# A change to a kernel

A Trainium2 kernel in raw Bass. Each change is traced through the code before it is run; then its result is given, and at the end why.

## The inputs

From the reference program:

~~~python
D_MODEL = 2048
BATCH = 1
SEQ = 256
DEPTH = 1
N_META = 16
BLOCK = 128
PAD = BLOCK - N_META
EPS = 1e-6
NEG = -1e30
FOX_HEADS = 8
FOX_HEAD_DIM = D_MODEL // 16
FOX_WIDTH = FOX_HEADS * FOX_HEAD_DIM
CONV_CH = D_MODEL // 2
CONV_K = 3
GLA_HEADS = 4
GLA_DK = D_MODEL // 16
GLA_DV = D_MODEL // 8
GLA_RANK = 16
GLA_TAU = 16.0
D_FF = D_MODEL * 11 // 4
MLP_CONV_K = 3
SPLIT_SIZES = (FOX_WIDTH, FOX_WIDTH, FOX_WIDTH, FOX_HEADS,
               CONV_CH, CONV_CH, CONV_CH,
               GLA_HEADS * GLA_DK, GLA_HEADS * GLA_DK, GLA_HEADS * GLA_DV, GLA_HEADS * GLA_DV, GLA_RANK,
               D_MODEL, D_MODEL, D_MODEL)
N_IN = sum(SPLIT_SIZES)
SPLIT_POINTS = tuple(sum(SPLIT_SIZES[:i + 1]) for i in range(len(SPLIT_SIZES) - 1))
FOX_F_START = 3 * FOX_WIDTH
kernel_name = 'hybrid_fox_shortconv_gla_block'
_drawn_inputs = setup_inputs
def setup_inputs(seed: int = 0) -> dict:
    key = jax.random.key(seed)
    ks = jax.random.split(key, 20)
    def nrm(k, shape, scale):
        return jax.random.normal(k, shape, jnp.float32) * scale
    w_in = nrm(ks[3], (DEPTH, D_MODEL, N_IN), D_MODEL ** -0.5)
    w_in = w_in.at[:, :, FOX_F_START:FOX_F_START + FOX_HEADS].multiply(0.1)
    return {
        'x': nrm(ks[0], (BATCH, SEQ, D_MODEL), 1.0),
        'meta_tokens': nrm(ks[1], (N_META, D_MODEL), 1.0),
        'norm1_g': 1.0 + nrm(ks[2], (DEPTH, D_MODEL), 0.1),
        'w_in': w_in,
        'fox_b_f': 3.0 + nrm(ks[4], (DEPTH, FOX_HEADS), 0.1),
        'gate_b': nrm(ks[5], (DEPTH, 3 * D_MODEL), 0.01),
        'conv_w': nrm(ks[6], (DEPTH, CONV_K, CONV_CH), CONV_K ** -0.5),
        'gla_w_g2': nrm(ks[7], (DEPTH, GLA_RANK, GLA_HEADS * GLA_DK), GLA_RANK ** -0.5),
        'gla_b_g': nrm(ks[8], (DEPTH, GLA_HEADS * GLA_DK), 0.1),
        'gla_norm_g': 1.0 + nrm(ks[9], (DEPTH, GLA_HEADS * GLA_DV), 0.1),
        'w_a_o': nrm(ks[10], (DEPTH, FOX_WIDTH, D_MODEL), FOX_WIDTH ** -0.5),
        'w_b_o': nrm(ks[11], (DEPTH, CONV_CH, D_MODEL), CONV_CH ** -0.5),
        'w_c_o': nrm(ks[12], (DEPTH, GLA_HEADS * GLA_DV, D_MODEL), (GLA_HEADS * GLA_DV) ** -0.5),
        'w_o': nrm(ks[13], (DEPTH, D_MODEL, D_MODEL), D_MODEL ** -0.5),
        'norm2_g': 1.0 + nrm(ks[14], (DEPTH, D_MODEL), 0.1),
        'w_up': nrm(ks[15], (DEPTH, D_MODEL, 2 * D_FF), D_MODEL ** -0.5),
        'mlp_conv_w': nrm(ks[16], (DEPTH, MLP_CONV_K, 2 * D_FF), MLP_CONV_K ** -0.5),
        'w_down': nrm(ks[17], (DEPTH, D_FF, D_MODEL), D_FF ** -0.5),
        'final_norm_g': 1.0 + nrm(ks[18], (D_MODEL,), 0.1),
    }
def setup_inputs(seed=0):
    import zlib
    import numpy as np
    out = dict(_drawn_inputs(seed))
    spreads = {}
    factors = {'fox_b_f': 50.656, 'gate_b': 24.155, 'gla_b_g': 4.522}
    for name, (base, spread) in spreads.items():
        noise = np.random.default_rng([zlib.crc32(name.encode()), seed]).standard_normal(out[name].shape)
        drawn = base * np.exp(spread * noise) if base else spread * noise
        out[name] = __import__('jax').numpy.asarray(drawn.astype(out[name].dtype))
    for name, factor in factors.items():
        out[name] = (out[name] * factor).astype(out[name].dtype)
    return out
~~~

## The kernel

This version passes the check below. Parts that the changes do not touch are left out, as marked.

~~~python
from contextlib import ExitStack
import concourse.bass as bass
from concourse import mybir
ALU = mybir.AluOpType
ACT = mybir.ActivationFunctionType
F32 = mybir.dt.float32
F32R = mybir.dt.float32r
AX_X = mybir.AxisListType.X
P = 128
EPS = 1e-6
NEG = -1e30
SLOTS = 4
LOOK = 3
KJ = 4
# ... lines 15 to 40 left out
def hybrid_layer(nc, x, meta_tokens, norm1_g, w_in, fox_b_f, gate_b, conv_w, gla_w_g2, gla_b_g,
                 gla_norm_g, w_a_o, w_b_o, w_c_o, w_o, norm2_g, w_up, mlp_conv_w, w_down,
                 final_norm_g, out):
    _, SEQ, D = x.shape
    META = meta_tokens.shape[0]
    T = META + SEQ
    KT = D // P
    FH = fox_b_f.shape[1]
    CONV_K, CH = conv_w.shape[1:]
    FW = w_a_o.shape[1]
    RANK, GK = gla_w_g2.shape[1:]
    GH = GK // P
# ... lines 53 to 59 left out
    C0 = Q0 - (CONV_K - 1)
    NC = T - C0
# ... lines 62 to 67 left out
    assert META == 2 * SB and SEQ == 2 * P and FW == CH == GV == 8 * P and DV == 2 * P and CONV_K == 3
# ... lines 69 to 81 left out
    NWC, XC = 32, 256
    BR = Phase(None, GH, [4] * 9, double=(3,))
    GT = Phase(BR, D // COLS, [4, 4, 4, 3, 3])
# ... lines 85 to 91 left out
    GT_SET = tuple(BR_SET[s] + BR.trips * BR_PER[s] for s in range(2))
# ... lines 93 to 95 left out
    with ExitStack() as ctx:
        def sem(name):
            return ctx.enter_context(nc.semaphore(name))
# ... lines 99 to 101 left out
        ps = ctx.enter_context(nc.psum_tensor("ps", [P, 8, 512], F32))
        AUX = [ps[:, 4 + b, :] for b in range(4)]
        def pset(s, n):
            return ps[:, 4:7:2, 0:n] if s == 2 else ps[:, 2 * s:2 * s + 2, 0:n]
        raw = sb("raw", [P, SLOTS, KJ * COLS])
        hi = sb("hi", [P, SLOTS, KJ * COLS], F32R)
        lo = sb("lo", [P, SLOTS, KJ * COLS], F32R)
        hT = sb("hT", [P, KT, T])
        par = sb("par", [P, 3 * KT + 3 * KT + 8 + GH])
        cvw = sb("cvw", [P, CONV_K, CH // P])
        mcw = sb("mcw", [P, CONV_K, 2 * FT])
        N2, NF, GB, GN, BG = KT, 2 * KT, 3 * KT, 6 * KT, 6 * KT + 8
        NPAR = BG + GH
        ones_r = sb("ones_r", [32 + FH, P], F32R)
        ident = sb("ident", [P, P])
# ... lines 117 to 123 left out
        g1 = sb("g1", [P, KT])
# ... lines 125 to 128 left out
        xh = sb("xh", [P, KT, T], F32R, xn_scope)
        xl = sb("xl", [P, KT, T], F32R, xn_scope)
        pro = ExitStack()
        xa = sb("xa", [P, XC], F32, pro)
        xb = sb("xb", [P, 2, D], F32, pro)
        prow = sb("prow", [P, 5, P], F32, pro)
        nw = sb("nw", [P, KT, NWC], F32, pro)
        nws = sb("nws", [P, KT, NWC], F32, pro)
        wg2 = sb("wg2", [P, GK], F32, pro)
        fsel = sb("fsel", [P, FH], F32, pro)
        msel = sb("msel", [P, META], F32, pro)
# ... lines 140 to 145 left out
        xsq = sb("xsq", [P, 2, 512], F32, pro)
        ssq = sb("ssq", [P, 9], F32, pro)
        sst = sb("sst", [P, 5, 3], F32, pro)
# ... lines 149 to 186 left out
        cc, ch = fv[:, :, 0:NC], fk[:, :, 0:NC]
# ... lines 188 to 205 left out
        mix_h = sb("mix_h", [P, KT, NQ], F32R, gtt)
        mix_l = sb("mix_l", [P, KT, NQ], F32R, gtt)
# ... lines 208 to 214 left out
        act_h = sb("act_h", [P, FT, SEQ], F32R, upt)
        act_l = sb("act_l", [P, FT, SEQ], F32R, upt)
        uu = sb("uu", [P, 2, NQ], F32, upt)
        yg = sb("yg", [P, 2, SEQ], F32, upt)
        yu = sb("yu", [P, 2, SEQ], F32, upt)
# ... lines 220 to 222 left out
        h3 = sb("h3", [P, 2, SEQ])
        hg = sb("hg", [P, 2, SEQ])
        sq3 = sb("sq3", [P, 2, SEQ])
# ... lines 226 to 228 left out
        panel_used = sem("panel_used")
        set_free = [sem("set0_free"), sem("set1_free")]
        vec = sem("vec")
        x_in = [sem(f"x_in{c}") for c in range(4)]
        xa_in, xa_ps, xa_copied, wg2_in = sem("xa_in"), sem("xa_ps"), sem("xa_copied"), sem("wg2_in")
        g1_in, g1_ps, g1_ok = sem("g1_in"), sem("g1_ps"), sem("g1_ok")
        narrow_in, narrow_ok = sem("narrow_in"), sem("narrow_ok")
        par_in = sem("par_in")
        small_in = sem("small_in")
        sp_turn = sem("sp_turn")
# ... lines 239 to 245 stand in the diff
        xg_hi, xg_lo = sem("xg_hi"), sem("xg_lo")
        narrow_ps, nrw_ready, f_abs = sem("narrow_ps"), sem("nrw_ready"), sem("f_abs")
        z_ps, z_abs, z_min, z_exp, z_log, f_log = (sem(n) for n in ("z_ps", "z_abs", "z_min", "z_exp", "z_log", "f_log"))
        gate_ready = sem("gate_ready")
# ... lines 250 to 269 left out
        def panel(buf, s):
            return buf[:, s, :].rearrange("p (j n) -> p j n", j=KJ)
# ... lines 272 to 279 left out
            return row[:, META:T].rearrange("p (c t) -> p c t", c=2)
        wi = w_in[0]
        block = ctx.enter_context(nc.Block())
        @block.sync
# ... lines 284 to 292 stand in the diff
                    sp.sem_inc(sp_turn, 1)
                s = ph.slot(q)
                sp.dma_start(panel(raw, s), w[k0 * P:(k0 + KJ) * P, bass.ds(col, COLS)].rearrange("(j p) n -> p j n", p=P)
                             ).then_inc(landed[s], 16)
            def branch_panels(i, p_, col):
                for q in range(4):
                    load(BR, i, 4 * p_ + q, wi, q * KJ, i * COLS + col)
            for i in range(BR.trips):
                for p_, col in enumerate((SC_C, SC_H, SC_B)):
                    branch_panels(i, p_, col)
                    if i + p_ == 0:
                        for at, src, rows in ((N2, norm2_g[0], KT), (NF, final_norm_g, KT),
                                              (GB, gate_b[0], 3 * KT), (GN, gla_norm_g[0], 8), (BG, gla_b_g[0], GH)):
                            sp.dma_start(prow[at:at + rows, 0, :], src.rearrange("(a b) -> a b", b=P)).then_inc(par_in, 16)
                        sp.dma_start(prow[0:CONV_K * CH // P, 1, :],
                                     conv_w[0].rearrange("k (a b) -> (k a) b", b=P)).then_inc(par_in, 16)
                        sp.dma_start(bf[:], fox_b_f[0].rearrange("(a b) -> a b", b=1)).then_inc(small_in, 16)
                        sp.wait_ge(g1_ps, 1)
                        for k in range(CONV_K):
                            sp.dma_start(prow[0:2 * FT, 2 + k, :], mlp_conv_w[0, k].rearrange("(a b) -> a b", b=P)).then_inc(par_in, 16)
                for q in range(4):
                    sp.wait_ge(lo_ready, BR.before(i, 12 + q))
                    s = BR.slot(12 + q)
                    for n, col in enumerate((GLA_Q, GLA_K)):
                        sp.dma_start(panel(raw, s)[:, :, n * P:(n + 1) * P],
                                     wi[q * KJ * P:(q + 1) * KJ * P, bass.ds(i * P + col, P)]
# ... lines 319 to 321 left out
            with sp.Fori(0, GT.trips) as i:
                for g in range(3):
                    for q in range(4):
                        load(GT, i, 4 * g + q, wi, q * KJ, i * COLS + (GATES + g * D))
                for g, w in enumerate((w_a_o, w_b_o, w_c_o)):
                    for q in range(2):
                        load(GT, i, 12 + 2 * g + q, w[0], q * KJ, i * COLS)
            with sp.Fori(0, WO.trips) as i:
                for q in range(8):
                    load(WO, i, q, w_o[0], (q % 4) * KJ, i * (2 * COLS) + (q // 4) * COLS)
            with sp.Fori(0, UP.trips) as i:
                for q in range(8):
                    load(UP, i, q, w_up[0], (q % 4) * KJ, i * COLS + (q // 4) * DFF)
            with sp.Fori(0, DN.trips) as i:
                for q in range(22):
                    load(DN, i, q, w_down[0], (q % 11) * KJ, i * (2 * COLS) + (q // 11) * COLS)
            for h in range(YP):
                for b in range(2):
                    sp.wait_ge(y_scaled, 2 * h + b + 1)
                    sp.dma_start(out[0, b * P:(b + 1) * P, h * (D // YP):(h + 1) * (D // YP)],
                                 ybuf[:, b, h * (D // YP):(h + 1) * (D // YP)]).then_inc(y_out, 16)
            sp.wait_ge(y_out, 2 * YP * 16)
        @block.gpsimd
        def _(pool):
            nc.gpsimd.memset(ident[:], 0.0).then_inc(const_set, 1)
            pool.wait_ge(const_set, 1)
            nc.gpsimd.affine_select(out=ident[:], in_=ident[:], compare_op=ALU.not_equal, fill=1.0, base=0,
# ... lines 349 to 364 left out
            for level, at in ((32, 0), (16, NA), (8, NA + 2 * P)):
                right = blocks(lmask[:, at:at + 2 * P], 2, 2 * level)[:, :, :, level:]
# ... lines 367 to 386 left out
            pool.wait_ge(g1_ok, 1)
            nc.gpsimd.tensor_tensor(nws[:], nw[:], g1[:].unsqueeze(2).broadcast_to([P, KT, NWC]), ALU.mult).then_inc(narrow_ok, 1)
        @block.scalar
        def _(act):
            def round_panel(ph, i, q):
                s = ph.slot(q)
                act.wait_ge(landed[s], ph.landed(i, q))
                act.wait_ge(panel_used, ph.before(i, q))
                nc.scalar.copy(hi[:, s, :], raw[:, s, :]).then_inc(hi_ready, 1)
# ... lines 396 to 441 stand in the diff
                        ins = nc.scalar.activation(flog[:, n * FS:(n + 1) * FS], AUX[n][0:FH, T:T + FS], ACT.Abs, bias=bf[:, 0:1])
                    ins.then_inc(f_abs, 1)
# ... lines 444 to 455 stand in the diff
            def mixers(i, q):
                if q == 0:
                    act.wait_ge(b_ready, i + 1)
                    nc.scalar.activation(bh[:], ball[:, bass.ds(i, 1), :].rearrange("p a t -> p (a t)"),
# ... lines 460 to 473 left out
                if q == 8:
                    act.wait_ge(kd_ps, i + 1)
                    nc.scalar.copy(kdtok0[:], AUX[0][0:META, 0:P])
                    nc.scalar.copy(kdtok[:], AUX[0][:, P:2 * P]).then_inc(kdtok_ready, 1)
                if q == 11:
                    act.wait_ge(gv_ps, i + 1)
                    nc.scalar.copy(gvt[:].rearrange("p c v -> p (c v)"), AUX[2][:, 0:2 * DV])
                    nc.scalar.copy(gvt0[:], AUX[3][0:META, 0:DV]).then_inc(gvt_ready, 1)
                if q == 13:
                    act.wait_ge(st0_ps, i + 1)
                    nc.scalar.copy(state[:, 0, :], AUX[3][:, 0:DV]).then_inc(st0_ready, 1)
                if q == 15:
                    act.wait_ge(go_ps, i + 1)
                    nc.scalar.activation(osq[:], ps[:, 5:8:2, Q0:T], ACT.Square)
# ... lines 488 to 491 left out
                if q == 17:
                    act.wait_ge(vt_ps, i + 1)
                    nc.scalar.copy(vtok[:].rearrange("p c h d -> p (c h d)"), AUX[2])
                    nc.scalar.copy(vtok0[:].rearrange("p h d -> p (h d)"), AUX[1][0:META, 0:2 * P]).then_inc(vtok_ready, 1)
# ... lines 496 to 498 left out
                if q == 21:
                    act.wait_ge(ctok_ps, i + 1)
                    nc.scalar.copy(ctok[:].rearrange("p b h -> p (b h)"), AUX[2][:, 0:2 * FH])
                    nc.scalar.copy(ctok0[:], AUX[2][0:QM, 2 * FH:3 * FH]).then_inc(ctok_copied, 1)
                if q in (22, 23):
                    h = q - 22
                    act.wait_ge(smax_ready, i * 2 + (h + 1))
                    for rows, a, b, t in ((P, 0, T, 0), (P, T, T + META + P, 1), (QM, T + META + P, 432, 2)):
                        ins = nc.scalar.activation(sc[0:rows, h, a:b], sc[0:rows, h, a:b], ACT.Exp,
                                                   bias=nmax[0:rows, h, t:t + 1], accum_out=psum_row[0:rows, h, t:t + 1])
# ... lines 509 to 512 left out
                if q in (26, 28):
# ... lines 514 to 517 left out
                    nc.scalar.copy(pt[:], AUX[0][:, 0:384])
                    nc.scalar.copy(pt0[:], AUX[2][0:META, 0:2 * P + QM]).then_inc(pt_copied, 1)
                if q == 27:
                    act.wait_ge(oc_full, i + 1)
                    nc.scalar.copy(bo_h[:, 2, bass.ds(i * 2, 2), :], sil[:]).then_inc(oc_hi, 1)
                if q == 30:
                    act.wait_ge(pv_ps, i * 2 + 2)
# ... lines 525 to 531 stand in the diff
                        mixers(i, q - SCQ)
                    elif i > 0:
                        mixers(i - 1, q + MXQ)
                    if q == SCQ - 1:
                        act.wait_ge(ob_full, i + 1)
                        nc.scalar.copy(bo_h[:, 1, bass.ds(i * 2, 2), :], cy).then_inc(ob_hi, 1)
            def gate_trip(i, first):
                for q in range(GT.n):
                    round_panel(GT, i, q + LOOK)
                    if first and q < SCQ:
                        mixers(BR.trips - 1, q + MXQ)
                    if first and q == 1:
                        nc.scalar.activation(warm[:], ones[:, 0:1], ACT.Sigmoid)
                    if q in (3, 7, 11):
                        g = q // 4
                        act.wait_ge(set_free[g % 2], i * 3 + (GT_SET[g % 2] + (1 + g // 2)))
                        for n in range(2):
                            ins = nc.scalar.activation(gate[:, g, n, :], gate[:, g, n, :], ACT.Sigmoid,
                                                       bias=par[:, bass.ds(i * 2 + (GB + g * KT + n), 1)])
                        ins.then_inc(gate_ready, 1)
                    if q == GT.n - 1:
                        act.wait_ge(mix_full, i + 1)
                        nc.scalar.copy(mix_h[:, bass.ds(i * 2, 2), :], mixf[:]).then_inc(mix_hi, 1)
# ... lines 555 to 557 left out
            with act.Fori(0, WO.trips) as i:
                for q in range(WO.n):
                    round_panel(WO, i, q + LOOK)
                    if q % 4 == 3:
                        pair = q // 4
                        act.wait_ge(set_free[pair], i + (WO_SET[pair] + 1))
                        nc.scalar.activation(osqm[:], hT[:, bass.ds(i * 4 + 2 * pair, 2), Q0:T], ACT.Square).then_inc(h2_squared, 1)
                        for n in range(2):
                            ins = nc.scalar.activation(xh[:, bass.ds(i * 4 + (2 * pair + n), 1), 0:NQ].rearrange("p a t -> p (a t)"),
                                                       hT[:, bass.ds(i * 4 + (2 * pair + n), 1), Q0:T].rearrange("p a t -> p (a t)"),
                                                       ACT.Copy, scale=par[:, bass.ds(i * 4 + (N2 + 2 * pair + n), 1)])
                        ins.then_inc(h2_hi, 1)
            def up_trip(i, first):
                for q in range(UP.n):
                    round_panel(UP, i, q + LOOK)
# ... lines 573 to 578 left out
                    if q == UP.n - 1:
                        act.wait_ge(act_full, i + 1)
                        nc.scalar.copy(act_h[:, bass.ds(i * 2, 2), :], yu[:]).then_inc(act_hi, 1)
# ... lines 582 to 584 left out
            def down_trip(i, last):
                for q in range(DN.n):
                    if not (last and q + LOOK >= DN.n):
                        round_panel(DN, i, q + LOOK)
                    if last and q == 2:
                        nc.scalar.activation(warm[:], ones[:, 0:1], ACT.Sqrt)
                    if q % 11 == 10:
                        pair = q // 11
                        act.wait_ge(set_free[pair], i + (DN_SET[pair] + 1))
                        nc.scalar.activation(sq3[:], h3[:], ACT.Square).then_inc(h3_squared, 1)
# ... lines 595 to 604 left out
        def _(dve):
            chain = [0, 0, 0]
            def link(ins):
                chain[2] += 1
                ins.then_inc(vec, 1)
# ... lines 610 to 620 left out
            def split_panel(ph, i, q):
                s = ph.slot(q)
                dve.wait_ge(hi_ready, ph.panel(i, q) + 1)
                nc.vector.tensor_tensor(lo[:, s, :], raw[:, s, :], hi[:, s, :].bitcast(F32),
                                        ALU.subtract).then_inc(lo_ready, 1)
# ... lines 626 to 636 left out
            def evacuate(dst, ph, i, q, st, n, a=0):
                pair_done(ph, i, q)
                r = rs1[:, a:a + n].unsqueeze(1).broadcast_to([P, 2, n])
                nc.vector.tensor_tensor(dst, pset(st, n), r, ALU.mult).then_inc(set_free[st], 1)
# ... lines 641 to 644 left out
            nc.vector.tensor_reduce(fsel[:], ident[:].rearrange("p (j r) -> p r j", r=NWC)[:, 0:FH, :], AX_X, ALU.add).then_inc(sel_ready, 1)
            nc.vector.tensor_reduce(msel[:], ident[:].rearrange("p (c m) -> p m c", m=META), AX_X, ALU.add).then_inc(sel_ready, 1)
            nc.vector.memset(sst[:], 1.0)
# ... lines 648 to 651 left out
            link(nc.vector.memset(subs(every[:])[:, :, 0:1], 1.0))
            dve.wait_ge(xa_ps, 1)
            for n in range(2):
                ins = nc.vector.tensor_copy(hT[:, n:KT:2, 0:META],
                                            ps[:, 1, n * P:(n + 1) * P].rearrange("p (c m) -> p c m", m=META))
# ... lines 657 to 689 stand in the diff
                    link(nc.vector.scalar_tensor_tensor(out=sst[:, 4, :], in0=sst[:, 4, :], scalar=-0.5, in1=sst[:, 0, :],
                                                        op0=ALU.mult, op1=ALU.mult))
                    linked(0)
                    link(nc.vector.scalar_tensor_tensor(out=sst[:, 2, :], in0=sst[:, 4, :], scalar=1.5, in1=sst[:, 2, :],
                                                        op0=ALU.add, op1=ALU.mult))
                    linked(0)
                    nc.vector.tensor_scalar(diag[:, 0:META], ident[:, 0:META], sst[:, 2, 2:3], None, ALU.mult)
# ... lines 697 to 710 stand in the diff
                        nc.vector.tensor_scalar(fmin[:, n * FS:(n + 1) * FS], AUX[n][0:FH, T:T + FS], bf[:, 0:1], 0.0, ALU.add, ALU.min)
                    for g in range(GH):
# ... lines 713 to 719 stand in the diff
                    dve.wait_ge(z_log, 1)
                    for g in range(GH):
                        for a, b in ((0, META), (META, META + P), (META + P, T)):
                            ins = nc.vector.tensor_tensor_scan(ball[:, g, a:b], zall[:, g, a:b], lall[:, g, a:b], 0.0, ALU.add, ALU.subtract)
# ... lines 724 to 728 left out
            def mixers(i, q):
# ... lines 730 to 732 left out
                if q == 14:
                    dve.wait_ge(st1_ready, i + 1)
                    link(nc.vector.memset(cst[:].bitcast(F32), 0.0))
                    for h in range(2):
                        ins = nc.vector.tensor_scalar(cneg[:, h, :], crow[:], ident[0:FH, bass.ds(i * 2 + h, 1)], -1.0,
# ... lines 738 to 759 left out
                if q == 5:
# ... lines 761 to 764 left out
                    for n, dst in ((1, kl), (0, ql)):
                        ins = nc.vector.tensor_tensor(dst[:, LV - 1, 0:META], last8, gqk[:, n, 0:META], ALU.mult)
                        if n:
                            link(ins)
                        ins = nc.vector.tensor_tensor(dst[:, :, META:T], ql[:, :, META:T],
# ... lines 770 to 867 left out
                if q == 30:
                    dve.wait_ge(oa_hi, i + 1)
                    nc.vector.tensor_tensor(bo_l[:, 0, bass.ds(i * 2, 2), :], ps[:, 5:8:2, Q0:T],
                                            bo_h[:, 0, bass.ds(i * 2, 2), :].bitcast(F32), ALU.subtract).then_inc(oa_lo, 1)
                if q == 3:
                    pair_done(BR, i, q + SCQ)
                    nc.vector.tensor_tensor(gqk[:, 1, :], ps[:, 1, 0:T], rs1[:], ALU.mult)
                    nc.vector.scalar_tensor_tensor(out=gqk[:, 0, Q0:T], in0=ps[:, 0, Q0:T], scalar=float(P) ** -0.5, in1=rs1[:, Q0:T],
                                                   op0=ALU.mult, op1=ALU.mult).then_inc(set_free[0], 1)
                if q == 19:
                    pair_done(BR, i, q + SCQ)
                    nc.vector.scalar_tensor_tensor(out=fq[:, :, Q0:T], in0=pset(0, NQ), scalar=float(P) ** -0.5,
                                                   in1=rs1[:, Q0:T].unsqueeze(1).broadcast_to([P, 2, NQ]),
                                                   op0=ALU.mult, op1=ALU.mult).then_inc(set_free[0], 1)
                if q in (7, 11, 15, 23):
# ... lines 883 to 891 stand in the diff
                    link(nc.vector.tensor_tensor(cc, cc, ch, ALU.mult))
                if q == 9:
                    linked(0)
                    for k in range(CONV_K):
                        for n in range(2):
                            tap = cvw[:, k, bass.ds(i * 2 + n, 1)]
                            if k == 0:
                                ins = nc.vector.tensor_scalar(cy[:, n, :], cc[:, n, 0:NQ], tap, None, ALU.mult)
                            else:
                                ins = nc.vector.scalar_tensor_tensor(out=cy[:, n, :], in0=cc[:, n, k:k + NQ], scalar=tap,
# ... lines 902 to 907 left out
                if q == SCQ - 1:
                    pair_done(BR, i, q)
                    nc.vector.tensor_tensor(cy, cy, pset(2, NQ), ALU.mult).then_inc(ob_full, 1)
                    dve.wait_ge(ob_hi, i + 1)
                    nc.vector.tensor_tensor(bo_l[:, 1, bass.ds(i * 2, 2), :], cy,
# ... lines 913 to 919 stand in the diff
                        mixers(i, q - SCQ)
                    elif i > 0:
                        mixers(i - 1, q + MXQ)
                    if q < SCQ:
                        conv_branch(i, q)
            straight_done()
            def gate_trip(i, first):
                if not first:
                    trip(1)
                for q in range(GT.n):
                    split_panel(GT, i, q + LOOK)
                    if first and q < SCQ:
                        mixers(BR.trips - 1, q + MXQ)
                    if q in (3, 7, 11):
                        g = q // 4
                        evacuate(gate[:, g], GT, i, q, g % 2, NQ, Q0)
# ... lines 936 to 964 left out
            with dve.Fori(0, WO.trips) as i:
                for q in range(WO.n):
                    split_panel(WO, i, q + LOOK)
                    if q % 4 == 3:
                        pair = q // 4
                        at = bass.ds(i * 4 + 2 * pair, 2)
                        pair_done(WO, i, q)
                        nc.vector.tensor_tensor(hT[:, at, Q0:T], hT[:, at, Q0:T], pset(pair, NQ), ALU.add).then_inc(set_free[pair], 1)
# ... lines 973 to 977 left out
                        for n in range(2):
                            one = bass.ds(i * 4 + (2 * pair + n), 1)
                            ins = nc.vector.scalar_tensor_tensor(
                                out=xl[:, one, 0:NQ], in0=hT[:, one, Q0:T], scalar=par[:, bass.ds(i * 4 + (N2 + 2 * pair + n), 1)],
                                in1=xh[:, one, 0:NQ].bitcast(F32), op0=ALU.mult, op1=ALU.subtract)
                        ins.then_inc(h2_lo, 1)
            def up_trip(i, first):
                trip(5)
                for q in range(UP.n):
                    split_panel(UP, i, q + LOOK)
# ... lines 988 to 1002 left out
                    if q % 4 == 3:
# ... lines 1004 to 1009 left out
                        for k in range(CONV_K):
                            for n in range(2):
                                tap = mcw[:, k, bass.ds(i * 2 + (half * FT + n), 1)]
                                if k == 0:
                                    ins = nc.vector.tensor_scalar(y[:, n, :], uu[:, n, 0:SEQ], tap, None, ALU.mult)
                                else:
                                    ins = nc.vector.scalar_tensor_tensor(out=y[:, n, :], in0=uu[:, n, k:k + SEQ], scalar=tap,
# ... lines 1017 to 1039 left out
            def down_trip(i, first, last):
                trip(1 if last else 4)
                for q in range(DN.n):
                    if not (last and q + LOOK >= DN.n):
                        split_panel(DN, i, q + LOOK)
# ... lines 1045 to 1048 left out
                    if q % 11 == 10:
                        pair = q // 11
                        pair_done(DN, i, q)
                        nc.vector.tensor_tensor(h3[:], hT[:, bass.ds(i * 4 + 2 * pair, 2), META:T], pset(pair, SEQ),
# ... lines 1053 to 1056 left out
                        for n in range(2):
                            ins = nc.vector.tensor_tensor(sqsum[:, 0:SEQ], sqsum[:, 0:SEQ], sq3[:, n, :], ALU.add)
# ... lines 1059 to 1070 left out
            link(nc.vector.tensor_scalar(tokst[:, 0, :], ps[:, 6:8, 0], 1.0 / D, EPS, ALU.mult, ALU.add))
# ... lines 1072 to 1091 left out
        def _(pe):
            def use_panel(ph, i, q, st, moving, n, first, last, skip=0):
                pe.wait_ge(lo_ready, ph.panel(i, q) + 1)
                s = ph.slot(q)
                for m in range(2):
                    a = 0 if m else skip
                    acc = pset(st, n)[:, m, a:]
                    for j in range(KJ):
# ... lines 1100 to 1103 left out
                        ins = nc.tensor.matmul(acc, w_lo, mh, start=False, stop=last and j == KJ - 1)
# ... lines 1105 to 1109 left out
            def keep_warm(n, bank):
                for _ in range(n):
                    nc.tensor.matmul(ps[:, bank, 0:P], ident[:], ident[:], start=True, stop=True)
            keep_warm(8, 3)
            pe.wait_ge(g1_in, 16)
            nc.tensor.transpose(ps[:, 2, 0:KT], prow[0:KT, 4, :], ident[0:KT, 0:KT]).then_inc(g1_ps, 1)
            pe.wait_ge(xa_in, 16)
# ... lines 1117 to 1160 stand in the diff
                    pe.wait_ge(par_ok, 1)
                    for n in range(2):
                        nc.tensor.matmul(AUX[n][0:FH, T:T + FS], fsel[:], nrw[:, n * FS:(n + 1) * FS], start=True, stop=True)
                    for g in range(GH):
                        nc.tensor.matmul(AUX[g][:, 0:T], wg2[:, g * P:(g + 1) * P], nrw[:], start=True, stop=True).then_inc(z_ps, 1)
            def gla_state_parts(i, q):
                if q == 7:
                    pe.wait_ge(kd_ready, i + 1)
                    nc.tensor.transpose(AUX[0][0:META, 0:P], kd[:, 0:META], ident[:])
                    nc.tensor.transpose(AUX[0][:, P:2 * P], kd[:, META:META + P], ident[:]).then_inc(kd_ps, 1)
                if q == 8:
                    pe.wait_ge(off_ready, i + 1)
                    for n, bank, at, skip in ((1, 1, 0, 0), (0, 1, 2 * P, 64), (2, 2, 0, 0), (3, 2, 2 * P, 0)):
                        for c in range(2):
                            tok = META + c * P
                            w = P - skip
                            nc.tensor.matmul(AUX[bank][:, at + c * w:at + (c + 1) * w], kl[:, n, tok:tok + P],
# ... lines 1178 to 1180 left out
                if q == 10:
                    pe.wait_ge(off_masked, i + 1)
                    pe.wait_ge(set_free[1], i * BR_PER[1] + (BR_SET[1] + 2))
                    for e in range(2):
                        for c in range(2):
                            nc.tensor.transpose(AUX[2][:, c * DV + e * P:c * DV + (e + 1) * P],
                                                gv[:, e, META + c * P:META + (c + 1) * P], ident[:])
                        ins = nc.tensor.transpose(AUX[3][0:META, e * P:(e + 1) * P], gv[:, e, 0:META], ident[:])
# ... lines 1189 to 1199 left out
            def gla_output(i):
# ... lines 1201 to 1203 left out
                for e in range(2):
                    o = AUX[1 + 2 * e]
                    cols = slice(e * P, (e + 1) * P)
                    ins = nc.tensor.matmul(o[:, 0:META], gvt0[:, cols], att[0:META, 0:META], start=True, stop=True)
                    for c in range(2):
                        tok = slice(META + c * P, META + (c + 1) * P)
                        nc.tensor.matmul(o[:, tok], gvt[:, c, cols], att[:, tok], start=True, stop=False)
                        ins = nc.tensor.matmul(o[:, tok], state[:, c, cols], qe[:, tok], start=False, stop=True)
                ins.then_inc(go_ps, 1)
            def fox_scores(i):
# ... lines 1214 to 1217 left out
                for h in range(2):
                    S = AUX[1 + 2 * h]
                    for at, q_at, keys in ((0, META + P, T), (T, META, META + P)):
                        nc.tensor.matmul(S[:, at:at + keys], fq[:, h, q_at:q_at + P], fk[:, h, 0:keys], start=True, stop=False)
                        nc.tensor.matmul(S[:, at:at + keys], ones_r[:], cst[:, h, 0:keys], start=False, stop=True)
                    at = T + META + P
                    nc.tensor.matmul(S[:, at:at + META], ones_r[:], cst[:, h, 0:META], start=True, stop=False)
                    nc.tensor.matmul(S[:, at:at + META], fq[:, h, Q0:Q0 + P], fk[:, h, 0:META], start=False,
                                     stop=True).then_inc(score_ps, 1)
                for c in range(2):
                    nc.tensor.transpose(AUX[2][:, c * FH:(c + 1) * FH], crow[:, META + c * P:META + (c + 1) * P],
                                        ident[0:FH, 0:FH])
                nc.tensor.transpose(AUX[2][0:QM, 2 * FH:3 * FH], crow[:, Q0:META], ident[0:FH, 0:FH]).then_inc(ctok_ps, 1)
            def fox_transposes(i, h):
# ... lines 1232 to 1237 left out
                nc.tensor.transpose(AUX[0][:, 0:P], sc[:, h, META + P:T], ident[:])
                nc.tensor.transpose(AUX[0][:, P:2 * P], sc[:, h, META:META + P], ident[:])
                nc.tensor.transpose(AUX[0][:, 2 * P:3 * P], sc[:, h, t1 + META:t1 + META + P], ident[:])
                nc.tensor.transpose(AUX[2][0:META, 0:P], sc[:, h, 0:META], ident[:])
                nc.tensor.transpose(AUX[2][0:META, P:2 * P], sc[:, h, t1:t1 + META], ident[:])
                nc.tensor.transpose(AUX[2][0:META, 2 * P:2 * P + QM], sc[0:QM, h, t1 + META + P:t1 + 2 * META + P],
                                    ident[0:QM, 0:QM]).then_inc(pt_ps, 1)
# ... lines 1245 to 1253 left out
            def mixers(i, q):
# ... lines 1255 to 1260 left out
                if q == 16:
                    pe.wait_ge(go_copied, i + 1)
                    pe.wait_ge(set_free[0], i * BR_PER[0] + (BR_SET[0] + 3))
                    for h in range(2):
                        for c in range(2):
                            nc.tensor.transpose(AUX[2][:, (2 * c + h) * P:(2 * c + h + 1) * P],
                                                fv[:, h, META + c * P:META + (c + 1) * P], ident[:])
                        ins = nc.tensor.transpose(AUX[1][0:META, h * P:(h + 1) * P], fv[:, h, 0:META], ident[:])
# ... lines 1269 to 1278 left out
            window = [(C0, NC), (C0, NC), (Q0, NQ)] + [(0, T)] * 4 + [(Q0, NQ)] * 2
            for i in range(BR.trips):
                for q in range(BR.n):
# ... lines 1282 to 1294 left out
                    use_panel(BR, i, q, st, x_window((q % 4) * KJ, a, n), n, q % 4 == 0, q % 4 == 3, Q0 if pair == 3 else 0)
# ... lines 1296 to 1301 left out
            def gate_trip(i, first):
                for q in range(GT.n):
                    if q < 12:
                        g, kq = q // 4, q % 4
                        st, before = g % 2, g // 2
                        mv = x_window(kq * KJ, Q0, NQ)
                        last = 3
                    else:
                        g, kq = (q - 12) // 2, q % 2
                        st, before = (g + 1) % 2, 1 + (g + 1) // 2
                        mv = (lambda g, k0: lambda j: (bo_h[:, g, k0 + j, :], bo_l[:, g, k0 + j, :]))(g, kq * KJ)
# ... lines 1313 to 1315 left out
                    if first and q == 12:
                        pe.wait_ge(oa_lo, BR.trips)
                    use_panel(GT, i, q, st, mv, NQ, kq == 0, kq == last)
                    if first and q < SCQ:
                        mixers(BR.trips - 1, q + MXQ)
# ... lines 1321 to 1323 left out
            with pe.Fori(0, WO.trips) as i:
                for q in range(WO.n):
# ... lines 1326 to 1329 left out
                    use_panel(WO, i, q, st, (lambda k0: lambda j: (mix_h[:, k0 + j, :], mix_l[:, k0 + j, :]))(kq * KJ),
                              NQ, kq == 0, kq == 3)
            def up_trip(i, first):
                for q in range(UP.n):
# ... lines 1334 to 1338 left out
                    use_panel(UP, i, q, st, x_window(kq * KJ, 0, NQ), NQ, kq == 0, kq == 3)
                    if first and q == 1:
                        pe.wait_ge(h2sq_sum, KT)
# ... lines 1342 to 1345 left out
            def transpose_rows(pair, count):
# ... lines 1347 to 1349 left out
                for b in range(2):
                    for n in range(2):
                        ins = nc.tensor.transpose(AUX[pair][:, b * COLS + n * P:b * COLS + (n + 1) * P],
                                                  hg[:, n, b * P:(b + 1) * P], ident[:])
                ins.then_inc(yt_ps, 1)
            def down_trip(i, first, last=False):
                for q in range(DN.n):
# ... lines 1357 to 1361 left out
                    use_panel(DN, i, q, st, (lambda k0: lambda j: (act_h[:, k0 + j, :], act_l[:, k0 + j, :]))(kq * KJ),
                              SEQ, kq == 0, kq == 10)
# ... lines 1364 to 1398 left out
~~~

## The check

Each version is built for the chip and then run in the instruction-level simulator with its race detector on. The run must end, and the outputs must be finite and agree with the reference within bounds. A version can fail by a data race, a semaphore race, a deadlock, NaN or inf, wrong values, a read of memory that it has not written, or a refusal by the build. The simulator fills memory that was never written with NaN and refuses most reads of bytes that still belong to an earlier tile. The race detector takes semaphore waits and drains, with what follows from them, as order. Queue order serves between TensorE's matmuls and transposes, except in the row-tile case below; on another engine it does not order a compute instruction's write after an earlier compute instruction's read, whatever the distance. It also counts as data races, when nothing orders them, two engines on one PSUM bank and 32-partition quadrant, reads included; two matmuls from different row tiles of one tiling mode into one bank and quadrant; and two Pool instructions in which different Q7 cores both read or both write the same 16 partitions, the cores being counted from each operand's start partition. A wait on an engine's compute instruction covers its earlier compute instructions. Most reads of SBUF or PSUM bytes last written under another tensor's name are refused, padding included.

## Change 1, to the kernel above

~~~diff
--- before.py
+++ after.py
@@ -239,7 +239,7 @@
         const_set, mask_step = sem("const_set"), sem("mask_step")
         narrow_zero = sem("narrow_zero")
         par_t, par_ok = sem("par_t"), sem("par_ok")
-        xt_ps, xt_copied, x_squared = sem("xt_ps"), sem("xt_copied"), sem("x_squared")
+        xt_ps, xt_copied, xt_copied_act, x_squared = sem("xt_ps"), sem("xt_copied"), sem("xt_copied_act"), sem("x_squared")
         msum_ps, stat_inv, stat_root, diag_ready, rs1_ps, rs1_ready = (
             sem(n) for n in ("msum_ps", "stat_inv", "stat_root", "diag_ready", "rs1_ps", "rs1_ready"))
         sel_ready = sem("sel_ready")
@@ -284,9 +284,6 @@
         def _(sp):
             sp.dma_start(prow[0:KT, 4, :], norm1_g[0].rearrange("(a b) -> a b", b=P)).then_inc(g1_in, 16)
             sp.dma_start(xa[:], meta_tokens.rearrange("m (c n) -> c m n", n=XC)).then_inc(xa_in, 16)
-            for c in range(4):
-                cols = slice(c * KJ * P, (c + 1) * KJ * P)
-                sp.dma_start(xb[:, :, cols], x[0, :, cols].rearrange("(b p) n -> p b n", p=P)).then_inc(x_in[c], 16)
             def load(ph, i, q, w, k0, col):
                 sp.wait_ge(lo_ready, ph.before(i, q))
                 if k0 == 0:
@@ -396,46 +393,56 @@
             def pair_done(ph, i, q):
                 act.wait_ge(panel_used, ph.panel(i, q) + 1)
             act.sem_inc(hi_ready, SLOTS)
+            for c in range(4):
+                cols = slice(c * KJ * P, (c + 1) * KJ * P)
+                act.dma_start(xb[:, :, cols], x[0, :, cols].rearrange("(b p) n -> p b n", p=P)).then_inc(x_in[c], 16)
             act.wait_ge(const_set, 3)
             nc.scalar.activation(warm[:], ones[:, 0:1], ACT.Sqrt)
             act.wait_ge(g1_ps, 1)
             nc.scalar.copy(g1[:], ps[:, 2, 0:KT]).then_inc(g1_ok, 1)
-            act.wait_ge(g1_ok, 1)
-            def square_input(c):
+            act.wait_ge(xa_in, 16)
+            nc.scalar.activation(xsq[:, 0, 0:XC], xa[:], ACT.Square, accum_out=ssq[:, 8:9]).then_inc(x_squared, 1)
+            def square_input(n):
+                c, b = n // 2, n % 2
                 act.wait_ge(x_in[c], 16)
-                for b in range(2):
-                    if c:
-                        act.wait_ge(x_squared, 2 * c + b - 1)
-                    nc.scalar.activation(xsq[:, b, :], xb[:, b, c * 512:(c + 1) * 512], ACT.Square,
-                                         accum_out=ssq[:, 4 * b + c:4 * b + c + 1]).then_inc(x_squared, 1)
+                act.wait_ge(x_squared, max(1, n))
+                nc.scalar.activation(xsq[:, (n + 1) % 2, :], xb[:, b, c * 512:(c + 1) * 512], ACT.Square,
+                                     accum_out=ssq[:, 4 * b + c:4 * b + c + 1]).then_inc(x_squared, 1)
             def round_input(pair):
-                act.wait_ge(xt_copied, pair + 1)
+                if pair % 2:
+                    act.wait_ge(xt_copied_act, pair // 2 + 1)
+                else:
+                    act.wait_ge(xt_copied, pair // 2 + 1)
                 for kt in (2 * pair, 2 * pair + 1):
                     ins = nc.scalar.activation(xh[:, kt, :], hT[:, kt, :], ACT.Copy, scale=g1[:, kt:kt + 1])
                 ins.then_inc(xg_hi, 1)
+            square_input(0)
+            act.wait_ge(g1_ok, 1)
+            act.wait_ge(xa_copied, 1)
             for c in range(4):
-                square_input(c)
-                if c == 0:
-                    act.wait_ge(xa_copied, 1)
+                act.wait_ge(xt_ps, 2 * c + 2)
+                nc.scalar.copy(hT[:, 4 * c + 2:4 * c + 4, META:T], ps[:, 6:8, 0:SEQ]).then_inc(xt_copied_act, 1)
                 round_input(2 * c)
                 round_input(2 * c + 1)
-                if c:
-                    round_panel(BR, 0, c - 1)
-            act.wait_ge(xa_in, 16)
-            act.wait_ge(x_squared, 7)
-            nc.scalar.activation(xsq[:, 0, 0:XC], xa[:], ACT.Square, accum_out=ssq[:, 8:9]).then_inc(x_squared, 1)
+                round_panel(BR, 0, c)
             def first_branch(q):
                 if q == 0:
+                    for n in range(1, 4):
+                        square_input(n)
+                if q == 1:
+                    for n in range(4, 8):
+                        square_input(n)
+                if q == 2:
                     act.wait_ge(stat_inv, 1)
                     nc.scalar.activation(sst[:, 2, :], sst[:, 1, :], ACT.Sqrt).then_inc(stat_root, 1)
-                if q == 2:
+                if q == 5:
                     act.wait_ge(par_t, 1)
                     nc.scalar.copy(par[:, N2:], AUX[0][:, N2:NPAR])
                     nc.scalar.copy(cvw[:].rearrange("p k a -> p (k a)"), AUX[0][:, NPAR:NPAR + NCV])
                     nc.scalar.copy(mcw[:].rearrange("p k a -> p (k a)"), AUX[0][:, NPAR + NCV:NPAR + NCV + CONV_K * 2 * FT]
                                    ).then_inc(par_ok, 1)
                     act.wait_ge(par_ok, 1)
-                if q == 5:
+                if q == 7:
                     act.wait_ge(small_in, 16)
                     act.wait_ge(z_min, 1)
                     for n in range(2):
@@ -444,12 +451,12 @@
                     for g in range(GH):
                         ins = nc.scalar.activation(lall[:, g, :], AUX[g][:, 0:T], ACT.Abs, bias=par[:, BG + g:BG + g + 1])
                     ins.then_inc(z_abs, 1)
-                if q == 6:
+                if q == 8:
                     act.wait_ge(f_abs, 1)
                     nc.scalar.activation(flog[:], flog[:], ACT.Exp, scale=-1.0)
                     act.wait_ge(z_abs, 1)
                     nc.scalar.activation(lall[:], lall[:], ACT.Exp, scale=-1.0).then_inc(z_exp, 1)
-                if q == 7:
+                if q == 9:
                     act.wait_ge(z_exp, 1)
                     nc.scalar.activation(flog[:], flog[:], ACT.Ln, bias=ones[0:FH, 0:1]).then_inc(f_log, 1)
                     nc.scalar.activation(lall[:], lall[:], ACT.Ln, bias=ones[:, 0:1]).then_inc(z_log, 1)
@@ -525,7 +532,8 @@
                     nc.scalar.copy(bo_h[:, 0, bass.ds(i * 2, 2), :], ps[:, 5:8:2, Q0:T]).then_inc(oa_hi, 1)
             for i in range(BR.trips):
                 for q in range(BR.n):
-                    round_panel(BR, i, q + LOOK)
+                    if i + q > 0:
+                        round_panel(BR, i, q + LOOK)
                     if i == 0 and q < SCQ:
                         first_branch(q)
                     if q >= SCQ:
@@ -657,33 +665,30 @@
             ins.then_inc(xa_copied, 1)
             def copy_input(pair):
                 dve.wait_ge(xt_ps, pair + 1)
-                at = 4 + 2 * (pair % 2)
-                nc.vector.tensor_copy(hT[:, 2 * pair:2 * pair + 2, META:T], ps[:, at:at + 2, 0:SEQ]).then_inc(xt_copied, 1)
+                nc.vector.tensor_copy(hT[:, 2 * pair:2 * pair + 2, META:T], ps[:, 4:6, 0:SEQ]).then_inc(xt_copied, 1)
             def split_input(pair):
                 dve.wait_ge(xg_hi, pair + 1)
                 for kt in (2 * pair, 2 * pair + 1):
                     ins = nc.vector.scalar_tensor_tensor(out=xl[:, kt, :], in0=hT[:, kt, :], scalar=g1[:, kt:kt + 1],
                                                          in1=xh[:, kt, :].bitcast(F32), op0=ALU.mult, op1=ALU.subtract)
                 ins.then_inc(xg_lo, 1)
-            copy_input(0)
-            for pair in range(1, KT // 2):
-                copy_input(pair)
-                split_input(pair - 1)
-                if pair in (5, 7):
-                    split_panel(BR, 0, (pair - 5) // 2)
-            split_input(KT // 2 - 1)
-            split_panel(BR, 0, 2)
+            for c in range(4):
+                copy_input(2 * c)
+                split_input(2 * c)
+                split_input(2 * c + 1)
+                split_panel(BR, 0, c)
+                if c == 0:
+                    dve.wait_ge(msum_ps, 1)
+                    link(nc.vector.tensor_copy(sst[0:META, 3, 2:3], ps[0:META, 3, 0:1]))
             def first_branch(q):
-                if q == 0:
+                if q == 1:
                     dve.wait_ge(x_squared, 9)
                     link(nc.vector.tensor_reduce(sst[:, 3, 0:2], ssq[:, 0:8].rearrange("p (b c) -> p b c", b=2), AX_X, ALU.add))
-                    dve.wait_ge(msum_ps, 1)
-                    link(nc.vector.tensor_copy(sst[0:META, 3, 2:3], ps[0:META, 3, 0:1]))
                     linked(0)
                     link(nc.vector.tensor_scalar(sst[:, 0, :], sst[:, 3, :], 1.0 / D, EPS, ALU.mult, ALU.add))
                     linked(0)
                     nc.vector.reciprocal(sst[:, 1, :], sst[:, 0, :]).then_inc(stat_inv, 1)
-                if q == 1:
+                if q == 2:
                     dve.wait_ge(stat_root, 1)
                     link(nc.vector.tensor_tensor(sst[:, 4, :], sst[:, 2, :], sst[:, 2, :], ALU.mult))
                     linked(0)
@@ -697,14 +702,14 @@
                     for b in range(2):
                         ins = nc.vector.tensor_scalar(diag[:, META + b * P:META + (b + 1) * P], ident[:], sst[:, 2, b:b + 1], None, ALU.mult)
                     ins.then_inc(diag_ready, 1)
-                if q == 2:
+                if q == 4:
                     dve.wait_ge(rs1_ps, 1)
                     nc.vector.tensor_copy(rs1[:], AUX[3][:, 0:T]).then_inc(rs1_ready, 1)
                     dve.wait_ge(rs1_ready, 1)
-                if q == 4:
+                if q == 5:
                     dve.wait_ge(narrow_ps, 1)
                     nc.vector.tensor_tensor(nrw[:], AUX[1][:, 0:T], rs1[:], ALU.mult).then_inc(nrw_ready, 1)
-                if q == 5:
+                if q == 6:
                     dve.wait_ge(z_ps, 2)
                     dve.wait_ge(small_in, 16)
                     for n in range(2):
@@ -713,7 +718,7 @@
                         dve.wait_ge(z_ps, g + 1)
                         ins = nc.vector.tensor_scalar(zall[:, g, :], AUX[g][:, 0:T], par[:, BG + g:BG + g + 1], 0.0, ALU.add, ALU.min)
                     ins.then_inc(z_min, 1)
-                if q == 8:
+                if q == 10:
                     dve.wait_ge(z_min, 1)
                     dve.wait_ge(f_log, 1)
                     nc.vector.tensor_tensor_scan(crow[:], fmin[:], flog[:], 0.0, ALU.add, ALU.subtract).then_inc(c_ready, 1)
@@ -883,9 +888,10 @@
                     dst, a, n = {7: (gv[:], 0, T), 11: (fv[:], 0, T), 15: (fk[:], 0, T), 23: (gr, Q0, NQ)}[q]
                     evacuate(dst, BR, i, q + SCQ, (q // 4) % 2, n, a)
             def conv_branch(i, q):
-                if q in (3, 7):
-                    dst = cc if q == 3 else ch
-                    evacuate(dst, BR, i, q, q // 4, NC, C0)
+                if q == (3 if i else 4):
+                    evacuate(cc, BR, i, 3, 0, NC, C0)
+                if q == 7:
+                    evacuate(ch, BR, i, 7, 1, NC, C0)
                 if q == 8:
                     dve.wait_ge(set_free[1], i * BR_PER[1] + (BR_SET[1] + 1))
                     dve.wait_ge(set_free[0], i * BR_PER[0] + (BR_SET[0] + 1))
@@ -913,7 +919,8 @@
                                             bo_h[:, 1, bass.ds(i * 2, 2), :].bitcast(F32), ALU.subtract).then_inc(bo_lo, 1)
             for i in range(BR.trips):
                 for q in range(BR.n):
-                    split_panel(BR, i, q + LOOK)
+                    if i + q > 0:
+                        split_panel(BR, i, q + LOOK)
                     if i == 0 and q < SCQ:
                         first_branch(q)
                     if q >= SCQ:
@@ -1117,44 +1124,51 @@
             for n in range(2):
                 ins = nc.tensor.transpose(ps[:, 1, n * P:(n + 1) * P], xa[:, n * P:(n + 1) * P], ident[:])
             ins.then_inc(xa_ps, 1)
-            keep_warm(4, 3)
-            for pair in range(KT // 2):
-                if pair % 2 == 0:
-                    pe.wait_ge(x_in[pair // 2], 16)
-                if pair >= 2:
-                    pe.wait_ge(xt_copied, pair - 1)
-                for kt in (2 * pair, 2 * pair + 1):
-                    cols = slice(kt * P, (kt + 1) * P)
-                    for b in range(2):
-                        ins = nc.tensor.transpose(AUX[kt % 4][:, b * P:(b + 1) * P], xb[:, b, cols], ident[:])
-                ins.then_inc(xt_ps, 1)
-                keep_warm(3, 3)
-            keep_warm(4, 3)
+            def input_chunk(c):
+                pe.wait_ge(x_in[c], 16)
+                if c:
+                    pe.wait_ge(xt_copied, c)
+                for pair in (2 * c, 2 * c + 1):
+                    if c and pair % 2:
+                        pe.wait_ge(xt_copied_act, c)
+                    for kt in (2 * pair, 2 * pair + 1):
+                        cols = slice(kt * P, (kt + 1) * P)
+                        for b in range(2):
+                            ins = nc.tensor.transpose(AUX[kt % 4][:, b * P:(b + 1) * P], xb[:, b, cols], ident[:])
+                    ins.then_inc(xt_ps, 1)
+            keep_warm(2, 3)
+            input_chunk(0)
+            pe.wait_ge(x_squared, 1)
+            pe.wait_ge(sel_ready, 2)
+            keep_warm(3, 2)
+            nc.tensor.matmul(ps[0:META, 3, 0:1], msel[:], ssq[:, 8:9], start=True, stop=True).then_inc(msum_ps, 1)
+            keep_warm(5, 2)
+            input_chunk(1)
+            keep_warm(3, 2)
             def first_branch(q):
-                if q == 0:
-                    pe.wait_ge(x_squared, 9)
-                    pe.wait_ge(sel_ready, 2)
-                    nc.tensor.matmul(ps[0:META, 3, 0:1], msel[:], ssq[:, 8:9], start=True, stop=True).then_inc(msum_ps, 1)
-                if q == 1:
+                if q < 2:
+                    input_chunk(q + 2)
+                if q == 4:
                     pe.wait_ge(par_in, 144)
-                    pe.wait_ge(xt_copied, KT // 2)
+                    pe.wait_ge(xt_copied, 4)
+                    pe.wait_ge(xt_copied_act, 4)
                     nc.tensor.transpose(AUX[0][:, 0:NPAR], prow[0:NPAR, 0, :], ident[0:NPAR, 0:NPAR])
                     nc.tensor.transpose(AUX[0][:, NPAR:NPAR + NCV], prow[0:NCV, 1, :], ident[0:NCV, 0:NCV])
                     for k in range(CONV_K):
                         at = NPAR + NCV + k * 2 * FT
                         ins = nc.tensor.transpose(AUX[0][:, at:at + 2 * FT], prow[0:2 * FT, 2 + k, :], ident[0:2 * FT, 0:2 * FT])
                     ins.then_inc(par_t, 1)
-                if q == 2:
+                if q == 5:
                     pe.wait_ge(diag_ready, 1)
                     nc.tensor.matmul(AUX[3][:, 0:T], ones[:], diag[:], start=True, stop=True).then_inc(rs1_ps, 1)
-                if q == 3:
+                if q == 5:
                     pe.wait_ge(narrow_ok, 1)
                     for k in range(KT // 4):
                         for j in range(4):
                             ins = nc.tensor.matmul(AUX[1][NWC * j:NWC * (j + 1), 0:T], nws[:, 4 * j + k, :], hT[:, 4 * j + k, :],
                                                    start=k == 0, stop=k == KT // 4 - 1, tile_position=(0, NWC * j))
                     ins.then_inc(narrow_ps, 1)
-                if q == 4:
+                if q == 6:
                     pe.wait_ge(nrw_ready, 1)
                     pe.wait_ge(wg2_in, 64)
                     pe.wait_ge(rs1_ready, 1)
~~~

### Trace

1. Hunks in order.
- Semaphore `xt_copied_act` is added.
- The four `xb` loads move from SP to the Activation queue.
- Activation: the `xa` square comes first, `square_input(n)` is per half with `xsq` slot (n+1)%2, the copy of banks 6 and 7 moves here, rounding is per chunk, and panel 3 is rounded early. `first_branch` steps shift to q 0,1,2,5,7,8,9.
- Vector: it copies only banks 4 and 5, splits per chunk, splits panel 3 early, and reads bank 3 (msum) in chunk 0. Steps shift to q 1,2,4,5,6,10. `cc` for i=0 is evacuated at q=4.
- TensorE: `input_chunk(0..3)`, msum between chunks 0 and 1, chunks 2 and 3 inside q=0 and q=1, later steps at q 4,5,5,6.

2. `x_in[c]` still has one DMA each with +16, and every reader waits for 16. A DMA from the Activation queue may write SBUF, and the DMA page of the Trainium skill names only the full 16 as completion. `xb` is written once, so nothing needs to precede these loads.

3. Does `xsq` reuse race? The `xa` square writes slot 0 and makes x_squared 1. n=0 waits 1 and writes slot 1 (count 2). n=1 waits 1, slot 0, whose writer gave count 1. n=2 waits 2, slot 1, writer n=0 gave 2. n=7 waits 7, slot 0, writer n=5 gave 7. The total is 9, and Vector at q=1 waits 9. `ssq` columns 4b+c are all distinct. Closed.

4. The wait `g1_ok` now follows `square_input(0)`, still ahead of the first `scale=g1`. The `xa_in` wait precedes the `xa` square. PE `keep_warm(3, 2)` overwrites bank 2, which the Activation engine read for `g1`. PE has `pe.wait_ge(x_squared, 1)` first, incremented by an instruction after the `g1` copy, so the read is covered. `keep_warm(2, 3)` touches bank 3 only.

5. Input banks. Chunk c writes pair 2c to banks 4,5 and pair 2c+1 to banks 6,7. Vector waits xt_ps 2c+1 and reads 4,5. Activation waits 2c+2 and reads 6,7. For c=1 PE waits xt_copied 1 before pair 2 and xt_copied_act 1 before pair 3. For c=3 both waits are 3. While Vector reads 4,5, PE is in 6,7. No shared bank is unordered.

6. `round_input`: pair 0 waits xt_copied 1, pair 1 waits xt_copied_act 1, pair 6 waits 4, pair 7 waits 4. These match. Activation also holds `xa_copied` for columns 0:META. `split_input(1)` on Vector reads `hT` written by Activation. xg_hi 2 comes after Activation's own wait on that copy, so it is covered.

7. msum: bank 3 is written after x_squared 1 and sel_ready 2; Vector waits msum_ps 1 and reads it. The next writes to bank 3 are panel 4 (set 1). That matmul waits for lo of panel 4, split at Vector q=1, later than the linked read. The later warmers use bank 2. The copy into `sst` comes after the `memset`: xg_hi depends on xa_copied, which follows the memset in Vector's stream. Ordered, and `linked(0)` at q=1 covers the reads of row 3.

8. Panel bookkeeping. Rounds and splits 0..3 are in the prologue, q=0 is skipped, and q=1 does panel 4. The order is 0,1,2,3,4,... with none doubled. Panel 0 needs kt 0..3; its split follows `split_input(1)`. Panel 1 follows pair 3, panel 3 follows pair 7. So lo_ready also covers `xl` and `xh`.

9. Could chunks 2 and 3 inside the loop deadlock? PE q=0 needs lo 0 (Vector c=0) and xt_copied 2 and xt_copied_act 2 (both engines' c=1, fed by chunk 1). PE q=1 needs lo 1 and the two counts at 3, from c=2, fed by chunk 2. PE q=3 needs lo 3, from c=3, fed by chunk 3. Either order of `first_branch` and `use_panel` works. Vector c=0 waits msum_ps, and PE needs only x_squared 1 for it. The hidden lines before `use_panel` may hold a wait; nothing printed shows one that breaks this.

10. Statistics. Activation q=1 rounds panel 4 (panel 0 used), then squares. Vector q=1 gives stat_inv. Activation q=2 gives the root. Vector q=2 gives diag_ready.

11. Vector q=4 waits rs1_ps, which PE gives at q=5. Is that circular? PE up to q=5 needs at most lo of panel 5, split at Vector q=2. PE q=4 needs par_in 144 = 9 DMAs and both copy counts at 4. par_in DMAs are issued after panels 0..3, needing only g1_ps. Not circular. The evacuation of `cc` at q=4 then comes after `rs1`, where q=3 would have read unwritten `rs1`; the `if i` keeps q=3 for later trips. Its only set-0 successor is pair 3, far behind.

12. Activation q=5 rounds panel 8 (panel 4 used), then takes par_t from PE q=4. PE q=5 narrow goes to AUX[1], free by xt_copied 4, and reads all of `hT`, covered by the two counts at q=4. Vector q=5 gives nrw_ready. PE q=6 needs nrw_ready, rs1_ready and par_ok before writing AUX[0..3]. AUX[2] was last read under xt_copied_act 4. Vector q=6 gives z_min and Activation q=7 gives z_abs after it. Activation q=7's round needs panel 6 used, which PE can reach.

13. Pair 2 (q=8) writes banks 4 and 6, read by z_abs and f_abs. The guard is in left-out lines. The original order also needed an explicit guard, since panel 8 was rounded ahead of those reads, and a wait for z_abs is reachable now. A guard on z_log would need Activation q=9, whose round 12 needs panel 8 used. No printed line shows that.

14. Activation q=9 gives f_log and z_log; Vector q=10 scans them after split 13, which needs round 13 and panel 9 used. PE reaches that. `ball` and `crow` are first needed from mixers at q>=12.

15. Prologue storage may be reused by branch buffers. `cc` is written after x_squared 9 and after rs1_ps, so after the `xb` and `prow` reads. Whether it overlays `nws`, or `cy` at q=9 overlays `zall`, stands in left-out lines.

16. Weighing: semaphore counts, banks and slot turns close on the printed lines. The riskiest new access is Activation's read of banks 6,7 beside PE's next chunk, closed by `pe.wait_ge(xt_copied_act, c)`. What remains is hidden aliasing and hidden PE waits. The forecast is a pass.

Verdict before the run: it passes the check (chance of passing: 77 in 100).

### Result

The version passed the check. It also gave the right result on a Trainium2 chip.

## Why change 1 passed

A near version failed with a data race:

~~~text
PsumBankConflict: PSUM bank conflict (core 0): DVE READ(ps) and the earlier PE WRITE(ps) both use PSUM bank 3, partitions 0-31, and nothing orders them: the earlier instruction is PE instruction #177 and engine DVE is only synchronized with PE instructions through #105.
Prior Instruction I-4608 :  PE Matmult out=[dt.float32@ps_set+1536:[[4096, 128], [1, 260]]] in=[dt.float32r@xh_set+828:[[4352, 128], [1, 260]], dt.float32r@lo_set+896:[[4096, 128], [1, 128]]] start_tensor_calc=False stop_tensor_calc=False tile_size=(128, 128) tile_position=(0, 0)  update:S[panel_used]++1
[cut]
~~~

From that version to this one:

~~~diff
--- before.py
+++ after.py
@@ -678,10 +678,11 @@
                 split_input(2 * c + 1)
                 split_panel(BR, 0, c)
+                if c == 0:
+                    dve.wait_ge(msum_ps, 1)
+                    link(nc.vector.tensor_copy(sst[0:META, 3, 2:3], ps[0:META, 3, 0:1]))
             def first_branch(q):
                 if q == 1:
                     dve.wait_ge(x_squared, 9)
                     link(nc.vector.tensor_reduce(sst[:, 3, 0:2], ssq[:, 0:8].rearrange("p (b c) -> p b c", b=2), AX_X, ALU.add))
-                    dve.wait_ge(msum_ps, 1)
-                    link(nc.vector.tensor_copy(sst[0:META, 3, 2:3], ps[0:META, 3, 0:1]))
                     linked(0)
                     link(nc.vector.tensor_scalar(sst[:, 0, :], sst[:, 3, :], 1.0 / D, EPS, ALU.mult, ALU.add))
~~~

The easiest place to break was PSUM bank 3. TensorE puts the meta-token sum into `ps[0:META, 3, 0:1]`, and panel 4 opens set 1, banks 2 and 3, over the same partitions.

The only wait printed in `use_panel` is `lo_ready, ph.panel(i, q) + 1`, which the Vector engine raises when it splits panel 4 in loop step q=1. In the passing version the read of bank 3 sits after `split_panel(BR, 0, c)` under `if c == 0`, with its own `msum_ps` wait. It therefore precedes that split on the Vector engine, and the wait for panel 4's split covers it.

The near version read inside `if q == 1`, after `split_panel(BR, i, q + LOOK)` had already released panel 4. The message names the pair: a Vector READ against a PE WRITE in bank 3, partitions 0-31. Its operands `xh_set+828`, `lo_set+896` and the 260 columns give kt 3, column 12, slot 0, second half, which fits panel 4. The `msum_ps` wait covered the sum's matmul, not the later one.

The kernel before the change read at q=0, also ahead of the split of panel 4. The deciding rule comes from the message, and the PSUM page of the Trainium skill agrees: engines are kept apart by bank and quadrant, whatever the address. The near version on a chip: not run.

The trace in hindsight. Step 7 decided it: it names panel 4 as the next writer of bank 3 and places its split after the read, which is the order that the near version lost. Step 9 has one false phrase, "PE needs only x_squared 1 for it": the matmul also stands behind `pe.wait_ge(sel_ready, 2)` and, through `input_chunk(0)`, the wait on `x_in[0]`. Neither depends on a later Vector step, so the conclusion stands. Step 11 calls pair 3 the "only set-0 successor" of the `cc` evacuation: pair 3 is the next one, but set 0 also serves the pairs read at mixer steps q=11 and q=19, which come later still, so nothing changes. The other counts recompute. Steps 9, 13 and 15 rested in part on left-out lines. The pass shows that no hidden PE wait closed a cycle there, that banks 4 and 6 were guarded at pair 2, and that no reused prologue storage was touched too early.

To carry over. When a read of a PSUM bank is moved on an engine that also releases panels to TensorE, check that it stays ahead of the release that lets the next matmul write that bank; a wait on the read's own producer does not hold back the next writer.
